# A change to a kernel

A Trainium2 kernel in raw Bass. Each change is traced through the code before it is run; then its result is given, and at the end why.

## The inputs

From the reference program:

~~~python
D_MODEL = 2048
BATCH = 1
SEQ = 2048
DEPTH = 1
CHUNK = 64
MEM_TOKENS = 256
MIX_WIDTH = D_MODEL
A_HEAD_DIM = 64
A_WIDTH = MIX_WIDTH // 2
A_HEADS = A_WIDTH // A_HEAD_DIM
A_KV_HEADS = max(1, A_HEADS // 8)
A_GROUP = A_HEADS // A_KV_HEADS
A_KV_WIDTH = A_KV_HEADS * A_HEAD_DIM
WINDOW = 128
WINDOW_CHUNKS = WINDOW // CHUNK
A_KEYS = WINDOW_CHUNKS * CHUNK
CONV_WIDTH = MIX_WIDTH // 4
CONV_TAPS = 3
MEM_HEADS = 4
MEM_WIDTH = MIX_WIDTH - A_WIDTH - CONV_WIDTH
MEM_HEAD_DIM = MEM_WIDTH // MEM_HEADS
N_BUCKETS = 32
MAX_DISTANCE = WINDOW
EPS = 1e-6
SPLIT_SIZES = (A_WIDTH, A_KV_WIDTH, A_KV_WIDTH, A_WIDTH,
               CONV_WIDTH, CONV_WIDTH, CONV_WIDTH, CONV_WIDTH,
               MEM_WIDTH, MEM_WIDTH)
IN_WIDTH = sum(SPLIT_SIZES)
kernel_name = "hymba_style_swa_sink_shortconv_memxattn_layer"
_drawn_inputs = setup_inputs
def setup_inputs(seed: int = 0) -> dict:
    key = jax.random.key(seed)
    ks = jax.random.split(key, 16)
    f32 = jnp.float32
    x = jax.random.normal(ks[0], (BATCH, SEQ, D_MODEL), f32)
    mem = jax.random.normal(ks[1], (BATCH, MEM_TOKENS, D_MODEL), f32)
    ln_gain = 1.0 + 0.02 * jax.random.normal(ks[2], (DEPTH, D_MODEL), f32)
    w_in = jax.random.normal(ks[3], (DEPTH, D_MODEL, IN_WIDTH), f32) * D_MODEL ** -0.5
    q_norm_a = 1.0 + 0.02 * jax.random.normal(ks[4], (DEPTH, A_HEAD_DIM), f32)
    k_norm_a = 1.0 + 0.02 * jax.random.normal(ks[5], (DEPTH, A_HEAD_DIM), f32)
    sinks = 0.5 * jax.random.normal(ks[6], (DEPTH, A_HEADS), f32)
    conv_w = jax.random.normal(ks[7], (DEPTH, CONV_TAPS, CONV_WIDTH), f32) * CONV_TAPS ** -0.5
    mem_ln_gain = 1.0 + 0.02 * jax.random.normal(ks[8], (DEPTH, D_MODEL), f32)
    w_mem_kv = jax.random.normal(ks[9], (DEPTH, D_MODEL, 2 * MEM_WIDTH), f32) * D_MODEL ** -0.5
    q_norm_m = 1.0 + 0.02 * jax.random.normal(ks[10], (DEPTH, MEM_HEAD_DIM), f32)
    k_norm_m = 1.0 + 0.02 * jax.random.normal(ks[11], (DEPTH, MEM_HEAD_DIM), f32)
    w_out = jax.random.normal(ks[12], (DEPTH, MIX_WIDTH, D_MODEL), f32) * MIX_WIDTH ** -0.5
    rel_bias = 0.5 * jax.random.normal(ks[13], (N_BUCKETS, A_HEADS), f32)
    return {"x": x, "mem": mem, "ln_gain": ln_gain, "w_in": w_in,
            "q_norm_a": q_norm_a, "k_norm_a": k_norm_a, "sinks": sinks, "conv_w": conv_w,
            "mem_ln_gain": mem_ln_gain, "w_mem_kv": w_mem_kv, "q_norm_m": q_norm_m,
            "k_norm_m": k_norm_m, "w_out": w_out, "rel_bias": rel_bias}
def setup_inputs(seed=0):
    import zlib
    import numpy as np
    out = dict(_drawn_inputs(seed))
    spreads = {}
    factors = {'ln_gain': 4.698,
     'q_norm_a': 57.51,
     'k_norm_a': 49.679,
     'sinks': 8.0,
     'mem_ln_gain': 41.3,
     'q_norm_m': 40.006,
     'k_norm_m': 40.375,
     'rel_bias': 8.0}
    for name, (base, spread) in spreads.items():
        noise = np.random.default_rng([zlib.crc32(name.encode()), seed]).standard_normal(out[name].shape)
        drawn = base * np.exp(spread * noise) if base else spread * noise
        out[name] = __import__('jax').numpy.asarray(drawn.astype(out[name].dtype))
    for name, factor in factors.items():
        out[name] = (out[name] * factor).astype(out[name].dtype)
    return out
~~~

## The kernel

This version passes the check below. Parts that the changes do not touch are left out, as marked.

~~~python
import itertools
import math
from contextlib import ExitStack
import numpy as np
import concourse.bass as bass
from concourse import mybir
F32 = mybir.dt.float32
F32R = mybir.dt.float32r
ALU = mybir.AluOpType
ACT = mybir.ActivationFunctionType
AX = mybir.AxisListType
P = 128
D = 2048
SEQ = 2048
MEM = 256
A_HEAD, A_KV = 64, 2
CHUNK = 64
KEYS = 2 * CHUNK
# ... lines 19 to 22 left out
TOK = 512
GROUPS = SEQ // TOK
KT = D // P
TT = TOK // P
CHUNKS = TOK // CHUNK
SLOT = 1024
HALF = SLOT // 2
KV_SLOTS, SB_SLOTS = 4, 8
Q_A, KV_A, G_A, B_C, C_C, X_C, G_C, Q_M, G_M = 0, 1024, 1280, 2304, 2816, 3328, 3840, 4352, 4864
TOKEN_BLOCKS = ("KV", "QA0", "QA1", "QM")
BLOCKS = ["KV", "QA0", "QA1", "QM", "C", "X", "B"]
# ... lines 34 to 37 left out
USES = len(BLOCKS)
MEM_USES = 2
MEM_DONE = 2
DONE = 3 * USES
# ... lines 42 to 53 left out
UNIT_AT = {17 + 2 * c: ("A", 0, c) for c in range(8)}
UNIT_AT.update({33 + 2 * c: ("A", 1, c) for c in range(8)})
UNIT_AT.update({34 + 2 * n: ("M", n // 2, n % 2) for n in range(8)})
UNIT_SLOTS = sorted(UNIT_AT)
UNIT = [UNIT_AT[s] for s in UNIT_SLOTS]
UNITS = len(UNIT)
LOCAL = [8 * a + c if kind == "A" else None for kind, a, c in UNIT]
LOCAL_UNITS = 2 * CHUNKS
LAST_LOCAL = max(u for u in range(UNITS) if UNIT[u][0] == "A")
FIRST_OF = {0: 0, 1: UNIT.index(("A", 1, 0)), 2: UNIT.index(("M", 0, 0))}
SCORES_AT = {s: u for u, s in enumerate(UNIT_SLOTS)}
MOVE_POS = {GROUP_SLOTS * g + s + 6: (g, u) for g in range(GROUPS) for s, u in SCORES_AT.items()}
# ... lines 66 to 71 stand in the diff
_s = 0
for _j, _b in enumerate(BLOCKS):
    _s += KV_SLOTS if _b == "KV" else SB_SLOTS
    LAST_SLOT[_s - 1] = (_j, _b)
# ... lines 76 to 86 left out
REL = KEYS + CHUNK - 1
ROW = REL + 1
PRODUCTS = (("A11", "B11"), ("S2", "T2"), ("A12", "B21"), ("S3", "T3"), ("S1", "T1"), ("A22", "T4"),
# ... lines 90 to 92 left out
HALF_K = KT // 2
PRODUCT_SLOTS = 4
PAIR_SLOTS = len(PRODUCTS) * PRODUCT_SLOTS
# ... lines 96 to 107 stand in the diff
X_RSQRT_AT = {4: 0, 7: 1, 10: 2, 13: 3}
X_SCALE_AT = {5: 0, 8: 1, 10: 2, 14: 3}
# ... lines 110 to 118 left out
LAST_LOAD_POS = {51: ("low", 0), 53: ("top", 1), 55: ("low", 2), 57: ("low", 1), 58: ("low", 3)}
HALF_LOAD_AT = {(0, 6): 0, (0, 12): 5, (0, 15): 4, (0, 18): 1, (0, 22): 2, (0, 26): 7, (1, 2): 6,
# ... lines 121 to 131 stand in the diff
def bucket_one_hot():
    rel = np.arange(REL) - (KEYS - 1)
# ... lines 134 to 140 left out
def program(nc, x, mem, ln_gain, w_in, q_norm_a, k_norm_a, sinks, conv_w, mem_ln_gain, w_mem_kv,
# ... lines 142 to 146 left out
    with ctx:
        def sb(name, shape, dt=F32):
            return ctx.enter_context(nc.sbuf_tensor(name, shape, dt))
        def bank(name, shape):
            return ctx.enter_context(nc.psum_tensor(name, shape, F32))
        def sem(name):
            return ctx.enter_context(nc.semaphore(name))
# ... lines 154 to 156 left out
        ungated = nc.alloc_sbuf_tensor_at("ungated", [P, KT, TOK], F32, offset=mix_at)
        early = nc.alloc_sbuf_tensor_at("early", [P, KT, TOK], F32, offset=mix_at + KT * TOK * 4)
# ... lines 159 to 200 left out
        vecs = sb("vecs", [P, VECS])
        mem_gain, gain = vecs[:, MEM_GAIN:MEM_GAIN + KT], vecs[:, GAIN:GAIN + KT]
# ... lines 203 to 209 stand in the diff
        neg_sink = sb("neg_sink", [P, 8])
        prev_mask = sb("prev_mask", [P, 1])
# ... lines 212 to 216 left out
        k_mean = sb("k_mean", [P, 8])
        k_scale = sb("k_scale", [P, 8])
# ... lines 219 to 237 stand in the diff
        vecs_ready = sem("vecs_ready")
        c_dma = sem("c_dma")
        c_pool = sem("c_pool")
        c_dve = sem("c_dve")
# ... lines 242 to 249 left out
        dense_done = sem("dense_done")
        bank_free = [sem(f"bank_free{b}") for b in range(4)]
# ... lines 252 to 280 left out
        q_squared = sem("q_squared")
# ... lines 282 to 285 left out
        biased = sem("biased")
# ... lines 287 to 290 left out
        exped = sem("exped")
        denom_ready = sem("denom_ready")
        inverted = sem("inverted")
        probs_ready = sem("probs_ready")
        turned = sem("turned")
        moved = [sem(f"moved{i}") for i in range(2)]
        probs_t_ready = sem("probs_t_ready")
        valued = sem("valued")
# ... lines 299 to 304 stand in the diff
        half_in = [sem(f"half_in{n}") for n in range(8)]
        x_gained = sem("x_gained")
# ... lines 307 to 318 left out
        sums_read = sem("sums_read")
        stage_in = sem("stage_in")
        resid_added = sem("resid_added")
        stored = {c: sem(f"stored_{c}") for c in ("c11", "c12", "c21", "c22")}
        block = ctx.enter_context(nc.Block())
        OUT_DONE = GROUPS * 3 * USES + MEM_DONE
        def product_stands(eng, r, i, t):
# ... lines 326 to 328 left out
            else:
                eng.wait_ge(half_used, 2 * (OUT_BASE + PRODUCT_SLOTS * (n + 1)))
# ... lines 331 to 334 left out
        def gating(r):
            return r % 4 < 2
# ... lines 337 to 371 left out
        def reads_of(r):
            return sum(READS_A_PAIR - 4 * gating(n) for n in range(r))
        def reads_in(r, i):
            return 4 * (i - (gating(r) and i > 2))
# ... lines 376 to 379 left out
        def sums_to(j):
            per_pair = 2 * PRODUCT_SLOTS * 3
            r, at = j // PAIR_SLOTS, j % PAIR_SLOTS
            done = sum(2 for a in range(at + 1) if PRODUCTS[a // PRODUCT_SLOTS][0] in ("S3", "S1", "S4"))
            return per_pair * r + done
# ... lines 385 to 387 left out
        def sums_stand(eng, done, b, slots):
            if b < 3:
# ... lines 390 to 396 stand in the diff
        def q_blocks(kind):
            return slice(12, 16) if kind == 2 else slice(4 * kind, 4 * kind + 4)
        def flat(rows, kind):
            return rows[:, q_blocks(kind), :].rearrange("p b t -> p (b t)")
        def mem_query(i, head):
            return flat(early, 2).rearrange("p (i h x) -> p i h x", i=4, h=M_HEADS)[:, i, head, :]
        def a_query(a, c, p):
            rows = slice(64 * (p // 2), 64 * (p // 2) + 64)
            return flat(early, a).rearrange("p (i t x) -> p i t x", i=4, t=TT)[
# ... lines 406 to 412 left out
        def regions_scored(eng, g, kq):
            if kq == 0:
                eng.wait_ge(scored, g * UNITS + 8)
            elif kq == 1:
                eng.wait_ge(scored, g * UNITS + LAST_LOCAL + 1)
            elif kq == 2:
                eng.wait_ge(conv_step, (g + 1) * CONV_STEPS)
            else:
                eng.wait_ge(scored, g * UNITS + UNITS)
# ... lines 422 to 428 left out
        def top_load(eng, kq):
            eng.wait_ge(h_stored, 16 * TT * GROUPS)
# ... lines 431 to 451 left out
        def _(sp):
            def weights(slot_mod, count, first, src):
                if not first:
                    sp.wait_ge(lo_ready, 2 * (count - 3))
                sp.dma_start(raw[:, slot_mod, :].rearrange("p (j c) -> p j c", c=src.shape[1]),
# ... lines 457 to 462 stand in the diff
            def store_queries(g, kind):
                sp.wait_ge(q_turned, g * 3 + kind + 1)
                sp.wait_ge(q_in[kind], 16 * g)
                sp.dma_start(q_rows[kind].rearrange("i (c j) x -> (i c) (j x)", j=4),
                             flat(ungated, kind)).then_inc(q_out[kind], 16)
            def load_queries(g, kind):
                sp.wait_ge(q_out[kind], 16 * (g + 1))
                sp.dma_start(flat(early, kind).rearrange("p (i x) -> p i x", i=4),
# ... lines 471 to 474 left out
            def vec(row, n, src):
                sp.dma_start(vec_rows[row:row + n, :], src).then_inc(vecs_in, 16)
# ... lines 477 to 482 left out
            for i, src in enumerate((q_norm_a, k_norm_a)):
                sp.dma_start(vec_rows[NORMS + i:NORMS + i + 1, :].rearrange("o (h d) -> o h d", h=2),
                             src.unsqueeze(1).broadcast_to([1, 2, A_HEAD])).then_inc(vecs_in, 16)
# ... lines 486 to 491 left out
            sp.dma_start(rel_tab[:, :], rel_bias).then_inc(c_dma, 16)
            sp.dma_start(sink[:, :], sinks).then_inc(c_dma, 16)
            sp.dma_start(gain_of[:, :], gain_rows).then_inc(c_dma, 16)
            for s in range(4, MEM_SLOTS):
                if s in FIRST_X_LOAD_AT:
                    tile = FIRST_X_LOAD_AT[s]
                    sp.dma_start(first_rows(2 + tile), rows_in(x, tile)).then_inc(first_in[tile], 16)
                if s == BIAS_IN_AT:
                    sp.wait_ge(bias_out, 16)
# ... lines 501 to 560 left out
        def _(pool):
# ... lines 562 to 587 left out
            def t_sum(g, n, first):
                done = 4 * (SB_SLOTS * g + n)
# ... lines 590 to 630 left out
            def add_resid(r, to, t, made, loaded):
                pool.wait_ge(sums_read, reads_of(r) + made)
                pool.wait_ge(stage_in, 64 * nth_pair(r) + loaded)
                nc.gpsimd.tensor_tensor(to[:, t, :], to[:, t, :], stage[:, t, :],
                                        ALU.add).then_inc(resid_added, 1)
            def mix(r, block, first, end):
                quarter, rows = gated_rows(r, block)
                gates = {"c11": stage, "c22": u3, "c21": p1, "c12": u2}[block]
                if first == 0:
                    pool.wait_ge(half_in[quarter + 4 * (block[1] == "2")], 16 * (r // 4) + 16)
                for t in range(first, end):
                    pool.wait_ge(silu_ready, 16 * nth_pair(r) + MIXED_COUNT[block] + t + 1)
                    to = rows[:, 4 * quarter + t, :]
                    nc.gpsimd.tensor_tensor(to, gates[:, t, :], to, ALU.mult).then_inc(mixed, 1)
            for j in range(OUT_SLOTS):
                if j + 2 < OUT_SLOTS:
# ... lines 647 to 653 stand in the diff
                    continue
                if at in (9, 10):
# ... lines 656 to 664 left out
        def _(act):
# ... lines 666 to 672 left out
            for b in (2, 3):
                act.sem_inc(bank_free[b], MEM_USES)
# ... lines 675 to 682 left out
            def x_load(g, n):
# ... lines 684 to 688 left out
                if n == 1:
                    act.wait_ge(rows_stored, 64 * g)
# ... lines 691 to 709 left out
            def x_scale_of(g, n):
                act.wait_ge(x_rstd, 2 + TT + g * TT + n + 1)
                act.wait_ge(x_squares, 2 + TT + g * TT + n + 1)
                nc.scalar.activation(x_bufs[n % 2], x_bufs[n % 2], ACT.Copy,
                                     scale=x_scale[:, 0:1]).then_inc(x_scaled, 1)
# ... lines 715 to 753 left out
            def rows_store(g, quarter):
                if quarter == 2:
                    for b in range(4):
                        act.wait_ge(bank_free[b], (g + 1) * USES + MEM_USES)
                else:
                    act.wait_ge(o_ready, g * UNITS + {0: 8, 1: LAST_LOCAL + 1, 3: UNITS}[quarter] + 1)
                act.dma_start(half_rows[4 * quarter:4 * quarter + 4, :, TOK * g:TOK * g + TOK]
                              .rearrange("b p t -> p b t"),
                              ungated[:, 4 * quarter:4 * quarter + 4, :]).then_inc(rows_stored, 16)
# ... lines 763 to 777 left out
            def values_kv(g, slots):
                act.wait_ge(valued, g * UNITS + 1)
# ... lines 780 to 790 left out
            def evacuate(j, name, g, slots):
                done = g * DONE + MEM_DONE + 3 * j
                if name == "KV":
                    values_kv(g, slots)
                elif name in TOKEN_BLOCKS:
                    rows = early[:, q_blocks(j - 1), :]
                    if name == "QM":
                        act.wait_ge(h_stored, 16 * TT * (g + 1))
                    for t in range(4):
# ... lines 800 to 816 stand in the diff
                    nc.scalar.activation(ungated[:, 8 + b, :], early[:, 8 + b, :], ACT.Copy,
                                         scale=taps[:, 2, b:b + 1]).then_inc(conv_first, 1)
            def softmax_exp(g, u):
                U = g * UNITS + u
                if UNIT[u][0] == "M":
                    act.wait_ge(shifted, U + 1)
                    act.wait_ge(turned, U + 1)
                    for h in range(2):
                        e = nc.scalar.activation(probs[:, u % 2, 256 * h:256 * h + 256],
                                                 ps_t[:, 256 * h:256 * h + 256], ACT.Exp,
                                                 bias=shift[:, h:h + 1],
# ... lines 828 to 834 stand in the diff
                                                 accum_out=total[:, p:p + 1])
                e.then_inc(exped, 1)
            def probs_high(g, u):
                U = g * UNITS + u
                act.wait_ge(moved[u % 2], g * 768 + (u // 2) * 64 + 64)
                if LOCAL[u]:
                    act.wait_ge(valued, g * UNITS + LOCAL.index(LOCAL[u] - 1) + 2)
                else:
                    act.wait_ge(valued, g * UNITS + 1)
                nc.scalar.activation(pt_hi[:, :], probs_t[:, u % 2, :, :].rearrange("p a q -> p (a q)"),
                                     ACT.Copy).then_inc(pt_high, 1)
            def attention_out(g, u):
                U = g * UNITS + u
                act.wait_ge(valued, U + 2)
# ... lines 849 to 871 left out
            for s in range(MEM_SLOTS):
                if s == SB_SLOTS - 1:
                    act.wait_ge(x_rstd, 2)
                    for m in range(2):
                        act.wait_ge(half_used, 2 * SB_SLOTS) if m else act.wait_ge(dense_done, 1)
                        nc.scalar.activation(stage[:, 2 + m, :], acc[m][:, :], ACT.Copy,
                                             scale=mem_scale[:, m:m + 1]).then_inc(bank_free[m], 1)
# ... lines 879 to 900 left out
            def a_high(j, h):
# ... lines 902 to 921 left out
                else:
                    act.wait_ge(t_stored, 16 * SB_SLOTS * GROUPS)
                if j in (2, 3):
                    act.wait_ge(o_ready, GROUPS * UNITS + 1)
                nc.scalar.activation(in_32s(a_parts(j, h)[0]), a_source(j, h),
                                     ACT.Copy).then_inc(a_hi_ready, 1)
            for g in range(GROUPS):
                base = g * GROUP_SLOTS + MEM_SLOTS
                last = g == GROUPS - 1
                for s in range(GROUP_SLOTS):
# ... lines 932 to 940 left out
                    if s in LAST_SLOT:
                        evacuate(*LAST_SLOT[s], g, base + s + 1)
# ... lines 943 to 952 stand in the diff
                        t_load(g, T_LOAD_AT[s])
# ... lines 954 to 964 left out
                    if not last and s in H_LOAD_AT:
# ... lines 966 to 973 stand in the diff
                gp = nth_pair(r)
                if block == "c11":
# ... lines 976 to 980 left out
                for t in range(TT):
# ... lines 982 to 985 left out
                    else:
                        i = {"c22": 4, "c21": 5, "c12": 6}[block]
                        act.wait_ge(sums_read, reads_of(r) + reads_in(r, i) - 4 + t + 1)
# ... lines 989 to 993 left out
            for j in range(OUT_SLOTS):
                r, at = j // PAIR_SLOTS, j % PAIR_SLOTS
                n = nth_pair(r)
                if at == 1 and r and not gating(r - 1):
                    act.wait_ge(sums_read, reads_of(r))
                    act.dma_start(rows_of(out, r - 1, 0, 1), u2[:, :, :]).then_inc(stored["c12"], 16)
# ... lines 1000 to 1031 left out
                if at == 14:
                    act.wait_ge(sums_read, reads_of(r) + 8)
                    act.dma_start(rows_of(out, r, 0, 0), stage[:, :, :]).then_inc(stored["c11"], 16)
                if at == 16:
                    act.wait_ge(stored["c11"], 16 * n + 16)
                    act.dma_start(stage[:, :, :], rows_of(x, r, 1, 1)).then_inc(stage_in, 16)
                if at == 20:
                    act.wait_ge(resid_added, 12 * n + 8)
                    act.dma_start(stage[:, :, :], rows_of(x, r, 1, 0)).then_inc(stage_in, 16)
# ... lines 1041 to 1047 stand in the diff
                act.wait_ge(sums_read, reads_of(PAIRS) - TT + t + 1)
                rows, cols = out_block(PAIRS - 1, 0, 1)
                act.dma_start(out[rows, cols].rearrange("(t p) c -> t p c", p=P)[t], u2[:, t, :]
                              ).then_inc(stored["c12"], 16)
            for c in ("c11", "c21", "c22"):
                act.wait_ge(stored[c], 16 * PAIRS // 2)
            act.wait_ge(stored["c12"], 16 * (PAIRS // 2 - 1 + TT))
        @block.vector
        def _(dve):
            dve.sem_inc(x_flipped, 1)
            nc.vector.memset(keys[:, :, :], 0.0).then_inc(c_dve, 1)
            nc.vector.memset(v_carry[:, :], 0.0).then_inc(c_dve, 1)
            nc.vector.memset(carry[:, :, :], 0.0).then_inc(c_dve, 1)
            nc.vector.memset(prev_mask[:, :], MASKED).then_inc(unmasked, 1)
            dve.wait_ge(c_dve, 3)
            def first_mean(tile):
# ... lines 1064 to 1066 left out
                nc.vector.tensor_scalar(x_mean[:, 1:2], x_sq[:, 0:1], 1.0 / D, EPS,
                                        ALU.mult, ALU.add).then_inc(x_meaned, 1)
            def first_scale(tile):
                dve.wait_ge(x_rstd, tile + 1)
                rows = first_rows(tile)
                nc.vector.tensor_scalar(rows, rows, x_scale[:, 0:1], None,
                                        ALU.mult).then_inc(x_scaled, 1)
# ... lines 1074 to 1090 left out
            def x_mean_of(g, n):
                dve.wait_ge(x_squares, 2 + TT + g * TT + n + 1)
                nc.vector.tensor_scalar(x_mean[:, 1:2], x_sq[:, 0:1], 1.0 / D, EPS,
                                        ALU.mult, ALU.add).then_inc(x_meaned, 1)
# ... lines 1095 to 1155 left out
            def query_means(g, kind):
                n = QCOLS[kind]
                dve.wait_ge(q_squared, g * 3 + kind + 1)
                nc.vector.tensor_reduce(
                    q_sq[:, 0:n], ungated[:, q_blocks(kind), :].rearrange(
                        "p t (h d) -> p (t h) d", h=n // 4), AX.X, ALU.add).then_inc(q_summed, 1)
                dve.wait_ge(q_summed, g * 3 + kind + 1)
                nc.vector.tensor_scalar(q_mean[:, 0:n], q_sq[:, 0:n], n / 4 / 512, EPS,
                                        ALU.mult, ALU.add).then_inc(q_meaned, 1)
# ... lines 1165 to 1186 left out
            def probs_low(g, u):
                dve.wait_ge(pt_high, g * LOCAL_UNITS + LOCAL[u] + 1)
                nc.vector.tensor_tensor(pt_lo[:, :],
                                        probs_t[:, u % 2, :, :].rearrange("p a q -> p (a q)"),
                                        pt_hi[:, :].bitcast(F32), ALU.subtract).then_inc(probs_t_ready, 1)
            def attention_sum(g, u):
                dve.wait_ge(o_low, g * LOCAL_UNITS + LOCAL[u] + 1)
                a, c = UNIT[u][1:]
                hi = ps_o[0:64, :].rearrange("p (b h e q) -> p h b e q", b=4, h=2, e=2)
                for h in range(2):
                    o = ungated[64 * h:64 * h + 64, 4 * a:4 * a + 4, CHUNK * c:CHUNK * c + CHUNK
                                ].rearrange("p b (e q) -> p b e q", e=2)
# ... lines 1199 to 1204 stand in the diff
                    conv_block(g, CONV_UNIT[s])
            def softmax(g, u):
                U = g * UNITS + u
                kind, a, c = UNIT[u]
                dve.wait_ge(scored, U + 1)
                pb = probs[:, u % 2, :]
                if kind == "M":
                    n, w = 2, 256
                    nc.vector.tensor_reduce(shift[:, 0:2],
# ... lines 1214 to 1222 stand in the diff
                        last = nc.vector.tensor_tensor(
                            pb[:, 256 * half:256 * half + 256], pair_bank(2 * half)[:, 0:256],
                            bias[:, 4 * a + 2 * half:4 * a + 2 * half + 2, :].rearrange(
                                "p b k -> p (b k)"), ALU.add)
                    last.then_inc(biased, 1)
                    dve.wait_ge(biased, A + 1)
                    if c == 0:
                        dve.wait_ge(unmasked, min(g, 1) + 1)
                        prev = pb.rearrange("p (b k) -> p b k", b=4)[:, :, 0:CHUNK]
# ... lines 1232 to 1259 stand in the diff
                    ).then_inc(turned, 1)
            def conv_block(g, b):
                u, y = early[:, 8 + b, :], ungated[:, 8 + b, :]
                done = g * CONV_STEPS + 2 * b
                def link(ins, n):
                    ins.then_inc(conv_step, 1)
                    dve.wait_ge(conv_step, done + n)
                dve.wait_ge(conv_first, 4 * g + b + 1)
                link(nc.vector.scalar_tensor_tensor(
                    out=y[:, 1:], in0=u[:, 0:TOK - 1], scalar=taps[:, 1, b:b + 1], in1=y[:, 1:],
                    op0=ALU.mult, op1=ALU.add), 1)
# ... lines 1271 to 1290 stand in the diff
                    values_low(g, slots)
                elif name == "X":
                    dve.wait_ge(h_stored, 16 * TT * (g + 1))
                    for b in range(4):
                        dve.wait_ge(bank_free[b], g * USES + MEM_USES + j)
                        sums_stand(dve, done, b, slots)
                        nc.vector.tensor_tensor(early[:, 8 + b, :], acc[b][:, :],
                                                ungated[:, 8 + b, :], ALU.mult
                                                ).then_inc(bank_free[b], 1)
                elif name == "B":
                    for b in range(4):
                        sums_stand(dve, done, b, slots)
                        y = ungated[:, 8 + b, :]
                        nc.vector.tensor_tensor(y, acc[b][:, :], y, ALU.mult).then_inc(bank_free[b], 1)
# ... lines 1305 to 1318 left out
            for i, width in enumerate((A_HEAD, M_HEAD)):
                nc.vector.scalar_tensor_tensor(
                    out=key_gain[:, i:i + 1], in0=norm_in[:, 2 * i:2 * i + 1],
                    scalar=width ** -0.5, in1=norm_in[:, 2 * i + 1:2 * i + 2],
                    op0=ALU.mult, op1=ALU.mult).then_inc(c_dve, 1)
            dve.wait_ge(c_dve, 5)
            def mem_raw():
                for m in range(2):
                    dve.wait_ge(bank_free[m], 1)
# ... lines 1328 to 1338 left out
            for half in range(2):
                dve.wait_ge(k_turned, half + 1)
                nc.vector.tensor_scalar(mem_k[:, :, P * half:P * half + P],
                                        (ps_o if half == 0 else ps_z)[:, :].rearrange(
                                            "p (h k) -> p h k", h=4),
                                        key_gain[:, 1:2], None, ALU.mult).then_inc(mem_ready, 1)
            for k in range(FIRST_TURNS[K_TURN_MEM][-1] + 1, KT):
                first_low(k)
# ... lines 1347 to 1353 stand in the diff
                name, k = PRODUCTS[i][0], 2 * s + h
                s2 = a_tile(r, "low", k)
                if name == "S3":
                    ins = (a_tile(r, "low", HALF_K + k), s2, ALU.subtract)
                elif name == "S1":
                    ins = (a_tile(r, "top", k), s2, ALU.add)
                elif name == "S4":
                    if gating(r):
# ... lines 1362 to 1364 left out
                    ins = (a_tile(r, "top", HALF_K + k), s2, ALU.subtract)
# ... lines 1366 to 1369 left out
                nc.vector.tensor_tensor(in_32s(s_sum[:, h, :]), *ins).then_inc(s_made, 1)
# ... lines 1371 to 1375 left out
            def s2_tiles(r, n):
                k0 = 2 * k_order(r, 1)[n]
                if gating(r):
                    for kq in (k0 // 4, 2 + k0 // 4):
                        dve.wait_ge(low_in[kq], 16 * (r // 4) + 16)
                    dve.wait_ge(top_in[k0 // 4], 16 * (r // 4) + 16)
                else:
                    dve.wait_ge(mixed, 32 * (r // 4) + (24 if k0 >= 4 else 28))
                for k in (k0, k0 + 1):
                    low = a_tile(r, "low", k)
                    nc.vector.tensor_tensor(low, low, a_tile(r, "top", k),
                                            ALU.subtract).then_inc(s2_step, 1)
                for k in (k0, k0 + 1):
                    low = a_tile(r, "low", k)
                    dve.wait_ge(s2_step, 16 * (r // 2) + 4 * n + (k - k0) + 1)
                    nc.vector.tensor_tensor(low, low, a_tile(r, "low", HALF_K + k),
                                            ALU.add).then_inc(s2_step, 1)
            def combine(r, i):
                out_to, addend = {1: (u2, p1), 2: (stage, stage), 3: (u3, p1), 4: (u3, u3), 5: (p1, p1),
                                  6: (u2, u2)}[i]
                if i == 1:
                    dve.wait_ge(p1_kept, 4 * r + 4)
                    buffer_free(dve, r, "c12")
                elif i == 3:
                    buffer_free(dve, r, "c22")
                elif not gating(r):
                    if i == 2:
                        dve.wait_ge(stage_in, 64 * nth_pair(r) + 32)
                    elif i == 4:
                        dve.wait_ge(resid_added, 12 * nth_pair(r) + 8)
                    elif i == 5:
                        dve.wait_ge(resid_added, 12 * nth_pair(r) + 12)
                for t in range(TT):
                    product_stands(dve, r, i, t)
                    nc.vector.tensor_tensor(out_to[:, t, :], product_banks(r, i)[t][:, :],
                                            addend[:, t, :], ALU.add).then_inc(sums_read, 1)
            for g in range(GROUPS):
                base = g * GROUP_SLOTS + MEM_SLOTS
                last = g == GROUPS - 1
                for s in range(GROUP_SLOTS):
# ... lines 1416 to 1418 left out
                    if s in LAST_SLOT:
                        evacuate(*LAST_SLOT[s], g, base + s + 1)
                    if s == KV_SLOTS:
                        def kv_raw():
                            dve.wait_ge(v_hi, g * 4 + 4)
                        key_means(stage[:, 2, :], stage[:, 3, :], A_HEAD, g + 2, kv_raw)
# ... lines 1425 to 1433 stand in the diff
                        turn_probs(g, SCORES_AT[s])
# ... lines 1435 to 1452 left out
            for j in range(OUT_SLOTS):
                r, at = j // PAIR_SLOTS, j % PAIR_SLOTS
                if at in COMBINE_AT and (j or at):
                    i = COMBINE_AT[at]
                    if i != 2 or not gating(r):
                        combine(r - (i == 6), i)
                if j + 2 < OUT_SLOTS:
                    for h in range(2):
# ... lines 1461 to 1468 stand in the diff
            pe.sem_inc(turned, 2)
            pe.sem_inc(valued, 1)
# ... lines 1471 to 1482 left out
            def feature_slot(s, par, count, uses):
                edge_slot = s == 0 or s == SB_SLOTS - 1
                pe.wait_ge(lo_ready, 2 * count + (2 if edge_slot else 1))
                for h, kk, b in in_order(1, 4, edge_slot):
                    if s == 0 and h == 0:
                        pe.wait_ge(bank_free[b], uses)
# ... lines 1489 to 1498 left out
            def token_slot(s, slots, par, count, uses, hi, lo, tiles):
# ... lines 1500 to 1504 left out
                for h, kk, t in in_order(inner, tiles, edge_slot):
                    if s == 0 and uses is not None and h == kk == 0:
                        pe.wait_ge(bank_free[t], uses)
# ... lines 1508 to 1549 left out
            def before_product(r, i, t):
                if i == 2:
                    pe.wait_ge(p1_kept, 4 * r + t + 1)
                elif i > 2:
                    if i == 4 and gating(r):
                        pe.wait_ge(silu_ready, 16 * nth_pair(r) + t + 1)
                    else:
                        pe.wait_ge(sums_read, reads_of(r) + (reads_in(r, i - 2) - 4) + t + 1)
                elif r:
# ... lines 1559 to 1565 stand in the diff
                    pe.wait_ge(bank_free[t], GROUPS * USES + MEM_USES)
            def mem_turn(quad):
# ... lines 1568 to 1582 left out
            def scores(g, u):
                U = g * UNITS + u
                kind, a, c = UNIT[u]
                which = 2 if kind == "M" else a
                if u == FIRST_OF[which]:
                    pe.wait_ge(q_in[which], 16 * (g + 1))
                    if which == 0:
                        pe.wait_ge(k_ready, g * 2 + 2)
# ... lines 1591 to 1606 stand in the diff
                                                a_query(a, c, p),
                                                keys[rows, a, CHUNK * c:CHUNK * c + KEYS],
                                                start=True, stop=True)
                last.then_inc(scored, 1)
            def values(g, u):
                U = g * UNITS + u
                kind, a, c = UNIT[u]
                if kind == "M":
                    pe.wait_ge(moved[u % 2], g * 768 + (u // 2) * 64 + 64)
                else:
                    pe.wait_ge(probs_t_ready, g * LOCAL_UNITS + LOCAL[u] + 2)
# ... lines 1618 to 1627 left out
                else:
                    if LOCAL[u] == 0:
# ... lines 1630 to 1632 left out
                    last = nc.tensor.matmul(ps_o[:, :], v, pt_lo[:, :], start=False, stop=True)
                last.then_inc(valued, 1)
# ... lines 1635 to 1641 stand in the diff
                last.then_inc(k_turned, 1)
            for quad in range(4):
# ... lines 1644 to 1726 left out
~~~

## The check

Each version is built for the chip and then run in the instruction-level simulator with its race detector on. The run must end, and the outputs must be finite and agree with the reference within bounds. A version can fail by a data race, a semaphore race, a deadlock, NaN or inf, wrong values, a read of memory that it has not written, or a refusal by the build. The simulator fills memory that was never written with NaN and refuses most reads of bytes that still belong to an earlier tile.

## Change 1, to the kernel above

~~~diff
--- before.py
+++ after.py
@@ -66,6 +66,7 @@
 SPLIT_AT = {s + 2: u for s, u in SCORES_AT.items() if UNIT[u][0] == "A"}
 VALUES_AT = {s + 3: u for s, u in SCORES_AT.items()}
 CONV_FIRST_AT = 44
+EDGES_AT = 8
 CONV_UNIT = {45: 0, 47: 1}
 CONV_AT = {49: 2, 50: 3}
 LAST_SLOT = {}
@@ -96,12 +97,15 @@
 PAIRS = 8
 GATE_COLUMNS = ((G_A, G_A + 512), (G_C, G_M))
 OUT_SLOTS = PAIRS * PAIR_SLOTS
-COMBINE_AT = {8: 1, 13: 2, 16: 3, 20: 4, 24: 5, 0: 6}
+COMBINE_AT = {8: 1, 13: 2, 20: 4, 0: 6}
+COMBINE_LATE_AT = {17: 3, 25: 5}
 READS_A_PAIR = 4 * (len(PRODUCTS) - 1)
-SILU_AT = {12: "c11", 21: "c22", 25: "c21"}
+SILU_AT = {12: "c11", 21: "c22", 26: "c21"}
 MIX_AT = {13: ("c11", 0, 2), 14: ("c11", 2, 4), 21: ("c22", 0, 3), 22: ("c22", 3, 4),
-          26: ("c21", 0, 2), 27: ("c21", 2, 4)}
-LAST_SILU_AT, LAST_MIX_AT = 1, {2: (0, 2), 3: (2, 4)}
+          27: ("c21", 0, 2)}
+LAST_SILU_AT = 1
+LAST_MIX_AT = {0: ("c21", 2, 4), 2: ("c12", 0, 2), 3: ("c12", 2, 4)}
+S2_EARLY_AT = 27
 MIXED_COUNT = {"c11": 0, "c22": 4, "c21": 8, "c12": 12}
 X_LOAD_AT = {1: 0, 4: 1, 7: 2, 10: 3}
 X_SQUARE_AT = {3: 0, 6: 1, 9: 2, 12: 3}
@@ -121,11 +125,11 @@
                 (1, 6): 3}
 X_HALF_LOAD_AT = {(2, 4): 0, (2, 6): 1, (2, 8): 2, (2, 23): 3, (3, 4): 4, (3, 6): 5, (3, 8): 6,
                   (3, 23): 7}
-T_LOAD_AT = {7: 0, 11: 1, 16: 2, 21: 3, 27: 4, 33: 5, 38: 6, 43: 7}
-T_SUM_AT = {8: (0, 0), 9: (0, 2), 13: (1, 0), 14: (1, 2), 17: (2, 0), 18: (2, 2), 22: (3, 0), 23: (3, 2),
+T_LOAD_AT = {7: 0, 11: 1, 18: 2, 23: 3, 27: 4, 33: 5, 38: 6, 43: 7}
+T_SUM_AT = {8: (0, 0), 9: (0, 2), 15: (1, 0), 16: (1, 2), 20: (2, 0), 21: (2, 2), 24: (3, 0), 25: (3, 2),
             29: (4, 0), 30: (4, 2), 34: (5, 0), 35: (5, 2), 39: (6, 0), 40: (6, 2), 44: (7, 0),
             45: (7, 2)}
-T_STORE_AT = {10: 0, 15: 1, 19: 2, 25: 3, 31: 4, 36: 5, 41: 6, 47: 7}
+T_STORE_AT = {10: 0, 17: 1, 22: 2, 26: 3, 31: 4, 36: 5, 41: 6, 47: 7}
 ROWS_STORE_AT = {36: 0}
 ROWS_STORE_NEXT = {1: (1, 3, 2)}
 ROWS_STORE_LATE = {4: 1, 5: 3, 6: 2}
@@ -203,7 +207,8 @@
         taps = vecs[:, TAPS:TAPS + 12].rearrange("p (t b) -> p t b", t=3)
         norm_in = vecs[:, NORMS:NORMS + 4]
         carry = sb("carry", [P, 4, 2])
-        edge = sb("edge", [P, 3, 4])
+        edge = sb("edge", [P, 4, 2])
+        edge_of = sb("edge_of", [P, 4])
         gain_of = sb("gain_of", [P, 4 * KT])
         key_gain = sb("key_gain", [P, 2])
         sink = sb("sink", [P, 8])
@@ -219,19 +224,18 @@
         q_sq = sb("q_sq", [P, 32])
         q_mean = sb("q_mean", [P, 32])
         q_scale = sb("q_scale", [P, 32])
-        neg_max = sb("neg_max", [P, 4])
         shift = sb("shift", [P, 4])
         sink_in = sb("sink_in", [P, 4])
-        sink_exp = sb("sink_exp", [P, 4])
         total = sb("total", [P, 4])
         denom = sb("denom", [P, 4])
-        inverse = sb("inverse", [P, 4])
         rel_tab = sb("rel_tab", [BUCKETS, 16])
         acc = [bank(f"acc{b}", [P, 512]) for b in range(4)]
         ps_s = bank("ps_s", [P, 512])
         ps_t = bank("ps_t", [P, 512])
         ps_o = bank("ps_o", [P, 512])
         ps_z = bank("ps_z", [P, 512])
+        inverse, neg_max = ps_z[:, 256:260], ps_z[:, 260:264]
+        sink_exp, sink_p = ps_z[:, 264:268], ps_z[:, 268:276]
         mem_gain_in = sem("mem_gain_in")
         vecs_in = sem("vecs_in")
         vecs_turned = sem("vecs_turned")
@@ -299,6 +303,7 @@
         o_ready = sem("o_ready")
         conv_first = sem("conv_first")
         conv_step = sem("conv_step")
+        edge_step = sem("edge_step")
         silu_ready = sem("silu_ready")
         mixed = sem("mixed")
         rows_stored = sem("rows_stored")
@@ -390,7 +395,7 @@
                 eng.wait_ge(dense_done, done + b + 1)
             else:
                 eng.wait_ge(half_used, 2 * slots)
-        CONV_STEPS = 2 * 4 + 4
+        CONV_STEPS = 2 * 4 + 2
         PAIR_ORDER = (0, 2, 1, 3)
         def pair_bank(p):
             return ps_s if p < 2 else ps_z
@@ -457,6 +462,8 @@
                              src.rearrange("(j p) c -> p j c", p=P)).then_inc(raw_in[slot_mod], 16)
             def move_probs(g, u):
                 sp.wait_ge(turned, g * UNITS + u + 3)
+                if g or u >= 2:
+                    sp.wait_ge(valued, g * UNITS + u)
                 for i in range(4):
                     sp.dma_start(probs_t[:, u % 2, i, :], blocks_t[32 * i:32 * i + 32, u % 2, :, :]
                                  ).then_inc(moved[u % 2], 16)
@@ -647,7 +654,7 @@
                     low((j + 2) % 4, OUT_BASE + j + 2)
                 r, at = j // PAIR_SLOTS, j % PAIR_SLOTS
                 if r and gating(r - 1) and at in LAST_MIX_AT:
-                    mix(r - 1, "c12", *LAST_MIX_AT[at])
+                    mix(r - 1, *LAST_MIX_AT[at])
                 if gating(r):
                     if at in MIX_AT:
                         mix(r, *MIX_AT[at])
@@ -800,17 +807,19 @@
                         sums_stand(act, done, t, slots)
                         nc.scalar.activation(rows[:, t, :], acc[t][:, :],
                                              ACT.Copy).then_inc(bank_free[t], 1)
-                    for t in range(4):
-                        act.wait_ge(bank_free[t], g * USES + MEM_USES + j + 1)
-                    act.wait_ge(rows_stored, 64 * g)
-                    nc.scalar.activation(flat(ungated, j - 1), flat(early, j - 1),
-                                         ACT.Square).then_inc(q_squared, 1)
                 elif name == "C":
                     act.wait_ge(x_flipped, (g + 1) * TT + 1)
                     for b in range(4):
                         sums_stand(act, done, b, slots)
                         nc.scalar.activation(ungated[:, 8 + b, :], acc[b][:, :],
                                              ACT.Copy).then_inc(bank_free[b], 1)
+            def query_squares(j, name, g):
+                if name in TOKEN_BLOCKS and name != "KV":
+                    for t in range(4):
+                        act.wait_ge(bank_free[t], g * USES + MEM_USES + j + 1)
+                    act.wait_ge(rows_stored, 64 * g)
+                    nc.scalar.activation(flat(ungated, j - 1), flat(early, j - 1),
+                                         ACT.Square).then_inc(q_squared, 1)
             def conv_latest_tap(g):
                 for b in range(4):
                     act.wait_ge(bank_free[b], g * USES + MEM_USES + 6)
@@ -828,7 +837,7 @@
                                                  accum_out=total[:, h:h + 1])
                 else:
                     act.wait_ge(sink_ready, g * LOCAL_UNITS + LOCAL[u] + 1)
-                    nc.scalar.activation(sink_exp[:, :], sink_in[:, :], ACT.Exp)
+                    nc.scalar.activation(sink_exp, sink_in[:, :], ACT.Exp)
                     for p in range(4):
                         s = probs[:, u % 2, P * p:P * p + P]
                         e = nc.scalar.activation(s, s, ACT.Exp, bias=shift[:, p:p + 1],
@@ -943,10 +952,14 @@
                     if s == CONV_FIRST_AT:
                         conv_latest_tap(g)
                     high((s + 2) % 4, base + s + 2)
+                    if s in LAST_SLOT:
+                        query_squares(*LAST_SLOT[s], g)
                     if s in VALUES_AT:
                         attention_out(g, VALUES_AT[s])
                     if s in SPLIT_AT:
                         probs_high(g, SPLIT_AT[s])
+                    if s in X_SCALE_AT:
+                        x_scale_of(g, X_SCALE_AT[s])
                     if s in T_STORE_AT:
                         t_store(g, T_STORE_AT[s])
                     if s in T_LOAD_AT:
@@ -966,8 +979,6 @@
                         h_load(act, g, H_LOAD_AT[s])
                     if s in SCORES_AT:
                         softmax_exp(g, SCORES_AT[s])
-                    if s in X_SCALE_AT:
-                        x_scale_of(g, X_SCALE_AT[s])
                     if s in X_SQUARE_AT:
                         x_square(g, X_SQUARE_AT[s])
             def gate_silu(r, block):
@@ -1041,7 +1052,7 @@
                 if at == 21:
                     act.wait_ge(sums_read, reads_of(r) + 16)
                     act.dma_start(rows_of(out, r, 1, 1), u3[:, :, :]).then_inc(stored["c22"], 16)
-                if at == 25:
+                if at == 27:
                     act.wait_ge(sums_read, reads_of(r) + 20)
                     act.dma_start(rows_of(out, r, 1, 0), p1[:, :, :]).then_inc(stored["c21"], 16)
             for t in range(TT):
@@ -1199,6 +1210,8 @@
                     last = nc.vector.tensor_tensor(o, hi[:, h], o, ALU.add)
                 last.then_inc(o_ready, 1)
             def beside_exp(g, s):
+                if s in SPLIT_AT:
+                    probs_low(g, SPLIT_AT[s])
                 if s in Q_TURN_UNIT:
                     turn_queries(g, *Q_TURN_UNIT[s])
                 if s in CONV_UNIT:
@@ -1214,9 +1227,10 @@
                                             ps_t[:, :].rearrange("p (h k) -> p h k", h=2), AX.X,
                                             ALU.max, negate=True).then_inc(shifted, 1)
                     dve.wait_ge(exped, U + 2)
-                    nc.vector.reciprocal(inverse[:, 0:2], total[:, 0:2]).then_inc(inverted, 1)
+                    inv = ps_t[:, 0:2]
+                    nc.vector.reciprocal(inv, total[:, 0:2]).then_inc(inverted, 1)
                 else:
-                    n, w = 4, KEYS
+                    n, w, inv = 4, KEYS, inverse
                     A = g * LOCAL_UNITS + LOCAL[u]
                     dve.wait_ge(turned, U + 1)
                     for half in range(2):
@@ -1232,28 +1246,28 @@
                         nc.vector.tensor_scalar(prev, prev, prev_mask[:, 0:1], None,
                                                 ALU.add).then_inc(masked, 1)
                         dve.wait_ge(masked, g * 2 + a + 1)
-                    nc.vector.tensor_reduce(neg_max[:, :], pb.rearrange("p (b k) -> p b k", b=4),
+                    nc.vector.tensor_reduce(neg_max, pb.rearrange("p (b k) -> p b k", b=4),
                                             AX.X, ALU.max, negate=True).then_inc(maxed, 1)
                     dve.wait_ge(maxed, A + 1)
-                    nc.vector.tensor_tensor(shift[:, :], neg_max[:, :],
+                    nc.vector.tensor_tensor(shift[:, :], neg_max,
                                             neg_sink[:, 4 * a:4 * a + 4], ALU.min).then_inc(shifted, 1)
                     dve.wait_ge(shifted, U + 1)
-                    nc.vector.tensor_tensor(sink_in[:, :], sink[:, 4 * a:4 * a + 4], shift[:, :],
+                    nc.vector.tensor_tensor(sink_in[:, :], sink_p[:, 4 * a:4 * a + 4], shift[:, :],
                                             ALU.add).then_inc(sink_ready, 1)
                     beside_exp(g, UNIT_SLOTS[u])
                     dve.wait_ge(exped, U + 2)
-                    nc.vector.tensor_tensor(denom[:, :], total[:, :], sink_exp[:, :],
+                    nc.vector.tensor_tensor(denom[:, :], total[:, :], sink_exp,
                                             ALU.add).then_inc(denom_ready, 1)
                     dve.wait_ge(denom_ready, A + 1)
-                    nc.vector.reciprocal(inverse[:, :], denom[:, :]).then_inc(inverted, 1)
+                    nc.vector.reciprocal(inverse, denom[:, :]).then_inc(inverted, 1)
                 dve.wait_ge(inverted, U + 1)
                 pv = pb.rearrange("p (b k) -> p b k", b=n)
-                nc.vector.tensor_tensor(pv, pv, inverse[:, 0:n].unsqueeze(2).broadcast_to([P, n, w]),
+                nc.vector.tensor_tensor(pv, pv, inv.unsqueeze(2).broadcast_to([P, n, w]),
                                         ALU.mult).then_inc(probs_ready, 1)
             def turn_probs(g, u):
                 dve.wait_ge(probs_ready, g * UNITS + u + 1)
                 if g or u >= 2:
-                    dve.wait_ge(valued, g * UNITS + u)
+                    dve.wait_ge(moved[u % 2], g * 768 + (u // 2) * 64)
                 nc.vector.transpose(
                     blocks_t[:, u % 2, :, :].rearrange("p j (b a) -> p j b a", b=4),
                     probs[:, u % 2, :].rearrange("p (b c j) -> p j b c", b=4, j=4)
@@ -1271,20 +1285,23 @@
                 link(nc.vector.scalar_tensor_tensor(
                     out=y[:, 2:], in0=u[:, 0:TOK - 2], scalar=taps[:, 0, b:b + 1], in1=y[:, 2:],
                     op0=ALU.mult, op1=ALU.add), 2)
+            def edge_products(g):
+                dve.wait_ge(conv_step, g * CONV_STEPS)
+                nc.vector.tensor_tensor(edge[:, :, 1], taps[:, 0, :], carry[:, :, 1],
+                                        ALU.mult).then_inc(edge_step, 1)
+                nc.vector.tensor_tensor(edge[:, :, 0], taps[:, 1, :], carry[:, :, 1],
+                                        ALU.mult).then_inc(edge_step, 1)
+                nc.vector.tensor_tensor(edge_of[:, :], taps[:, 0, :], carry[:, :, 0],
+                                        ALU.mult).then_inc(edge_step, 1)
+                dve.wait_ge(edge_step, 4 * g + 3)
+                nc.vector.tensor_tensor(edge[:, :, 0], edge[:, :, 0], edge_of[:, :],
+                                        ALU.add).then_inc(edge_step, 1)
             def conv_edges(g):
-                y = ungated[:, 8:12, :]
-                done = g * CONV_STEPS + 8
-                def link(ins, n):
-                    ins.then_inc(conv_step, 1)
-                    dve.wait_ge(conv_step, done + n)
-                nc.vector.tensor_tensor(edge[:, 0, :], taps[:, 1, :], carry[:, :, 1], ALU.mult)
-                nc.vector.tensor_tensor(edge[:, 1, :], taps[:, 0, :], carry[:, :, 0], ALU.mult)
-                link(nc.vector.tensor_tensor(edge[:, 2, :], taps[:, 0, :], carry[:, :, 1],
-                                             ALU.mult), 1)
-                nc.vector.tensor_tensor(y[:, :, 1], y[:, :, 1], edge[:, 2, :], ALU.add)
-                link(nc.vector.tensor_tensor(y[:, :, 0], y[:, :, 0], edge[:, 0, :], ALU.add), 2)
-                link(nc.vector.tensor_tensor(y[:, :, 0], y[:, :, 0], edge[:, 1, :], ALU.add), 3)
-                link(nc.vector.tensor_copy(carry[:, :, :], early[:, 8:12, TOK - 2:TOK]), 4)
+                y = ungated[:, 8:12, 0:2]
+                dve.wait_ge(edge_step, 4 * g + 4)
+                nc.vector.tensor_tensor(y, y, edge[:, :, :], ALU.add).then_inc(conv_step, 1)
+                nc.vector.tensor_copy(carry[:, :, :], early[:, 8:12, TOK - 2:TOK]).then_inc(conv_step, 1)
+                dve.wait_ge(conv_step, (g + 1) * CONV_STEPS)
             def evacuate(j, name, g, slots):
                 done = g * DONE + MEM_DONE + 3 * j
                 if name == "KV":
@@ -1347,7 +1364,8 @@
             dve.wait_ge(c_dma, 64)
             nc.vector.tensor_scalar(neg_sink[:, :], sink[:, :], -1.0, None,
                                     ALU.mult).then_inc(c_dve, 1)
-            dve.wait_ge(c_dve, 6)
+            nc.vector.tensor_copy(sink_p, sink[:, :]).then_inc(c_dve, 1)
+            dve.wait_ge(c_dve, 7)
             dve.wait_ge(bias_in, 16 * BIAS_LOADS)
             def a_sum(j, h):
                 r, i, s = j // PAIR_SLOTS, j % PAIR_SLOTS // PRODUCT_SLOTS, j % PRODUCT_SLOTS
@@ -1425,9 +1443,11 @@
                         key_scale(stage[:, 2, :], 8, A_HEAD, g + 2)
                     if s == K_TURN_SLOT:
                         keys_in(g)
+                    if s == EDGES_AT:
+                        edge_products(g)
                     if s in VALUES_AT and UNIT[VALUES_AT[s]][0] == "A":
                         attention_sum(g, VALUES_AT[s])
-                    if s in SPLIT_AT:
+                    if s in SPLIT_AT and s not in SCORES_AT:
                         probs_low(g, SPLIT_AT[s])
                     if s in SCORES_AT:
                         softmax(g, SCORES_AT[s])
@@ -1461,8 +1481,12 @@
                         a_sum(j + 2, h)
                     for h in range(2):
                         a_low(j + 2, h)
-                if r % 2 == 0 and 1 <= at <= PRODUCT_SLOTS:
+                if at in COMBINE_LATE_AT:
+                    combine(r, COMBINE_LATE_AT[at])
+                if r % 2 == 0 and (2 - gating(r)) <= at <= PRODUCT_SLOTS:
                     s2_tiles(r, at - 1)
+                if r % 4 == 1 and at == S2_EARLY_AT:
+                    s2_tiles(r + 1, 0)
             combine(PAIRS - 1, 6)
         @block.tensor
         def _(pe):
@@ -1559,7 +1583,7 @@
                     pe.wait_ge(sums_read, reads_of(r - 1) + reads_in(r - 1, 5 + i) - 4 + t + 1)
                 elif i == 0:
                     if t < 3:
-                        pe.wait_ge(exped, GROUPS * UNITS + 1)
+                        pe.wait_ge(probs_ready, GROUPS * UNITS)
                     else:
                         pe.wait_ge(o_ready, GROUPS * UNITS + 1)
                 else:
@@ -1591,16 +1615,20 @@
                     if which == 2:
                         pe.wait_ge(mem_ready, 2)
                 if kind == "M":
-                    if (a, c) == (0, 0):
-                        pe.wait_ge(exped, g * UNITS + 1)
-                    else:
-                        pe.wait_ge(exped, g * UNITS + UNIT.index(("M", (2 * a + c - 1) // 2, 1 - c)) + 2)
+                    if (a, c) != (0, 0):
+                        pe.wait_ge(probs_ready,
+                                   g * UNITS + UNIT.index(("M", (2 * a + c - 1) // 2, 1 - c)) + 1)
+                    elif g:
+                        pe.wait_ge(probs_ready, g * UNITS)
                     for h in range(2):
                         head = 2 * c + h
                         last = nc.tensor.matmul(ps_t[:, 256 * h:256 * h + 256], mem_query(a, head),
                                                 mem_k[:, head, :], start=True, stop=True)
                 else:
-                    pe.wait_ge(biased, g * LOCAL_UNITS + LOCAL[u])
+                    if LOCAL[u]:
+                        pe.wait_ge(probs_ready, g * UNITS + LOCAL.index(LOCAL[u] - 1) + 1)
+                    elif g:
+                        pe.wait_ge(probs_ready, (g - 1) * UNITS + LAST_LOCAL + 1)
                     for p in PAIR_ORDER:
                         rows = slice(64 * (p // 2), 64 * (p // 2) + 64)
                         last = nc.tensor.matmul(pair_bank(p)[:, P * (p % 2):P * (p % 2) + P],
@@ -1635,7 +1663,8 @@
             def turn_keys(g):
                 pe.wait_ge(k_normed, g + 2)
                 pe.wait_ge(x_free, 8 + KT)
-                pe.wait_ge(exped, g * UNITS + 1)
+                if g:
+                    pe.wait_ge(probs_ready, g * UNITS)
                 for t in range(TT):
                     last = nc.tensor.transpose(ps_t[:, P * t:P * t + P],
                                                stage[:, 2, P * t:P * t + P], ident[:, :])
~~~

### Trace

1. Hunks in order.
- Tables: adds `EDGES_AT = 8`. `COMBINE_AT` loses products 3 and 5 to `COMBINE_LATE_AT`. `SILU_AT`, `MIX_AT`, `LAST_MIX_AT` and the `T_*` slots move, and `S2_EARLY_AT` is new.
- SBUF: `edge` becomes [P,4,2] and `edge_of` is new. `neg_max`, `sink_exp` and `inverse` leave SBUF for `ps_z` columns 256:268, and `sink_p` takes 268:276.
- New semaphore `edge_step`. `CONV_STEPS` goes from 12 to 10.
- SP: `move_probs` also waits on `valued`.
- Pool: the last mix takes its block from the table.
- ACT: `query_squares` is split from `evacuate`, `x_scale_of` runs earlier in its slot, and the c21 store moves to 27.
- DVE: `probs_low` enters `beside_exp`, the M inverse lives in `ps_t[:, 0:2]`, `turn_probs` waits on `moved`, `edge_products` is added, `sink_p` is copied, and the combines and S2 move.
- PE: score banks, key turning and the first product wait on `probs_ready`.

2. Operand legality. The Trainium skill states that a VectorE instruction may take only one tensor input from PSUM. `shift` takes `neg_max` (PSUM) and `neg_sink` (SBUF). `sink_in` takes `sink_p` and `shift`, `denom` takes `total` and `sink_exp`, and the scaling takes `pv` and `inv`. Each has one PSUM input. All outputs there are F32, the bank is 512 columns wide, and 276 fits.

3. Does `start=True` destroy `sink_p`? Local scores write `pair_bank(p)[:, P * (p % 2):...]`, so columns 0 to 255. The skill says `first_mm` clears bits over the bank but leaves the data. ACT and DVE writes do not depend on the bits. Columns 256:276 survive.

4. Who writes whole `ps_z` after the copy? The memory keys are read from it by `(ps_o if half == 0 else ps_z)`, earlier on DVE than `tensor_copy(sink_p, ...)`. The remaining `first_low` calls also precede the copy. The copy follows `c_dma` 64 and is followed by a wait of `c_dve` 7: three memsets, two key gains, `neg_sink`, then the copy. Seven agrees. Some PE uses of the bank in the preamble are left out.

5. Bank conflict on `ps_z`. For local unit n, PE finishes (`scored`), then DVE bias-adds, reduces and writes `sink_in`. ACT writes `sink_exp` after `sink_ready`, and DVE returns only after `exped`. In between, `beside_exp` reads `probs_t`, queries and conv rows, none of them in this bank. PE's next local scores wait for `LOCAL.index(LOCAL[u] - 1) + 1`, the preceding local unit's `probs_ready`, which is after the last read of `inverse`. At g=1, u=0 the wait is `LAST_LOCAL + 1` = 23, since units 0 to 23 end with an M at slot 48. At g=0, u=0 no wait remains, but `q_in` needs `q_turned`, which follows the preamble on DVE.

6. `ps_t` for M. `inv` is written after `exped >= U + 2`, so both Exp reads are complete. The next M waits on the previous M's `probs_ready`: for (0,1) the index of (M,0,0) plus 1, for (1,0) that of (M,0,1) plus 1. `turn_keys` at g waits g*24, all prior units. The first M of a group follows `k_ready` through unit 0 as well. The first output product waits `probs_ready` 96, which covers three banks, and `o_ready` covers the fourth.

7. `move_probs`. `valued` begins at 1, so `valued >= gU + u` means unit u-2 has been consumed, which is the previous owner of `probs_t[:, u % 2]`. u=2 needs 2, unit 0. u=23 needs 23, unit 21. At g=1, u=0 the need is 24, unit 22, the same parity. The buffer is safe.

8. `turn_probs` overwrites `blocks_t[:, u % 2]`, whose reader is the move of u-2. Its wait `g * 768 + (u // 2) * 64` counts 12 moves of 64 per parity and group. u=2 needs 64, and g=1, u=1 needs 768. Full counts are awaited. The next increments need this very transpose, so no foreign DMA can meet the wait.

9. Does `probs_low` inside softmax close a cycle? Take slot 35. DVE emits `sink_in`, then waits for `pt_high` of the slot-33 unit. ACT does `probs_high` in slot 35 before `softmax_exp`. It needs that unit's move, which needs values of the slot-31 unit, PE slot 34. That needs `probs_low` from DVE slot 33. Dependencies run backwards in slots. The SP move stands at position s+6, while ACT at s+2 needs raw rows only to s+4. No cycle appears.

10. Is any `probs_low` lost or doubled? `SPLIT_AT` slots are 19 to 49, odd. Slots 19 to 47 hold A scores, where `beside_exp` runs. 49 goes through `s not in SCORES_AT`. Whether `beside_exp` is called elsewhere is left out.

11. Edges. y[0] needs tap1*carry1 + tap0*carry0, and y[1] needs tap0*carry1. `edge[:, :, 0]` and `edge[:, :, 1]` hold exactly these. Four `edge_step` increments per group match 4g+3 and 4g+4. `edge_products(g)` waits for g*10, after the last carry copy, and the carry copy waits for all the products. Conv blocks give 8 steps and the edges 2, so 10 matches.

12. ACT moves. `query_squares` keeps its four `bank_free` waits and the `rows_stored` wait. `x_scale_of` at slot 10 shares the slot with `X_RSQRT_AT[10]`. If that call sits in the lines between `t_load` and `softmax_exp`, ACT would wait on itself, but the place of the call is left out. The verdict cannot rest on it.

13. T slots. The chains are load 11, sums 15/16, store 17; load 18, sums 20/21, store 22; load 23, sums 24/25, store 26; load 27. Order is kept, and the last sum before each store sits one slot earlier.

14. Output phase. Product 3 ends at slot 15. Its late combine at 17 precedes product 5 at PE slot 20, which waits `reads_in(r, 3)`. Product 5 is combined at 25 late, before next product 0 at 28. The DVE order of combines stays 3, 4, 5, 6, so `sums_read` counts hold. Silu c21 at 26 follows, mixes run at 27 and next 0, and c12 at 2 and 3 keeps the `mixed` order.

15. S2. For r=2 and 6 the tile n=0 runs at slot 27 of r=1 and 5, and the normal loop starts at `2 - gating(r)` = 2. Gating pairs 0 and 4 start at 1. Each tile is made once, `s2_step` stays in order, and its `mixed` wait is unchanged. If it needs 28, Pool reaches that at next 0 without needing DVE beyond its `a_low(j + 2)`, which was issued before.

16. Weighing. Printed counts all agree. The riskiest new access is the long-lived `sink_p` and scratch in `ps_z`, closed by the `probs_ready` wait in `scores` and by `first_mm` leaving data in place. The unprinted placement of the rsqrt call leaves some doubt of a deadlock. The forecast is a pass.

Verdict before the run: it passes the check (chance of passing: 78 in 100).

### Result

The version failed with a data race.

~~~text
RaceCondition: Single-core race (core 0)
READ(u3_55) without proper synchronization with prior op WRITE(u3_55) which is DVE instruction #1414, but this READ is only synchronized with DVE instructions through #1413.
Prior Instruction I-12852 : DVE TensorTensor wait:S[dense_done]>=96 out=[dt.float32@u3_55_set:[[2048, 128], [1, 512]]] in=[dt.float32@acc0_set:[[512, 128], [1, 512]], dt.float32@xt_set:[[2048, 128], [1, 512]]] op=AluOpType.add  update:S[sums_read]++1
Current Instruction I-12868 : DVE TensorTensor wait:S[dense_done]>=99 out=[dt.float32@u3_55_set:[[2048, 128], [1, 512]]] in=[dt.float32@ps_s_set:[[512, 128], [1, 512]], dt.float32@u3_55_set:[[2048, 128], [1, 512]]] op=AluOpType.add  update:S[sums_read]++1
~~~

## Trying a fix

The READ is `combine(0, 4)`, tile 0: `u3` is output and addend, and its `dense_done` wait is 99. The prior WRITE, DVE instruction #1414, is `combine(0, 3)`, tile 0, at wait 96. After 86 for the groups, three counts a product give 95 + 1 and 98 + 1. Formerly product 3 was combined at slot 16, before DVE made the operands of slots 18 and 19, so the end of product 4 implied that write. `COMBINE_LATE_AT = {17: 3, ...}` puts it after `a_low(j + 2)` for slot 19, and `dense_done` no longer covers it, hence "through #1413". Combine 4 has to wait for combine 3's `sums_read` count, `reads_of(r) + reads_in(r, 3)`. A wait there keeps the late slot. Combine 5's `p1` is covered: product 5 on PE waits for combine 3.

~~~diff
--- before.py
+++ after.py
@@ -1424,4 +1424,6 @@
                     elif i == 5:
                         dve.wait_ge(resid_added, 12 * nth_pair(r) + 12)
+                if i == 4:
+                    dve.wait_ge(sums_read, reads_of(r) + reads_in(r, 3))
                 for t in range(TT):
                     product_stands(dve, r, i, t)
~~~

The count is 8 for a gating pair and 12 otherwise, on top of `reads_of(r)`, and all of it comes from DVE instructions issued before the wait, so no deadlock can arise. All four writes of `u3` are then complete before combine 4. No space is added. The remaining risk is a second fault hidden behind this one, in the early S2 tiles at slot 27 or the late c21 mix and `p1` reuse, whose guards are partly left out. Chance of passing: 80 in 100.

The patched version passed the check.

The run confirms that combine 4 lacked a wait covering combine 3's writes of `u3`, and that none of the faults feared in the forecast stops the check; the patched version was not run on a chip. The patch cures the fault and keeps the late slot. In non-gating pairs the wait adds nothing, since `resid_added` already covers it. Tile 0 now waits for all four writes, where its own would do. Of the 86 counts that the text before the run gives to the groups, 84 are theirs and 2 come from `MEM_DONE`.

## Why change 1 failed

Issue order on the vector queue does not count as completion. In a gating pair product 4 starts on `silu_ready`, and no wait in `combine` covered combine 3's writes; before the change, the operands made after combine 3 carried the order.

The Trainium skill says the DRAIN does not make a same-engine read safe, but one intervening vector op removed the stale read. Three adds intervene at least, so only the checker likely objects.

The trace in hindsight. Step 14 went wrong: "The DVE order of combines stays 3, 4, 5, 6, so `sums_read` counts hold". It checked counts and tensor-engine bank reuse, and took queue order for completion order between two combines on one engine. It never asked which wait covers `u3`.

The printed code showed it. `4: (u3, u3)` reads what `3: (u3, p1)` writes. In `combine` a gating pair has no branch for `i == 4`. In `before_product`, `if i == 4 and gating(r)` replaces the `sums_read` wait by `silu_ready`. Non-gating pairs are covered by `resid_added`, whose `add_resid` waits on `sums_read`; the calls that give its counts are left out.

Step 9 blames the wrong wait, without effect on its result: the move of the slot-33 unit, unit 8, waits `valued >= g * UNITS + 8`, the values of unit 6, the slot-29 unit, which PE makes in slot 32. The values of the slot-31 unit are awaited by `probs_high` itself, through `LOCAL.index(LOCAL[u] - 1) + 2`.

Step 16's "Printed counts all agree" did not settle ordering. Its leftover doubt, a deadlock at slot 10, did not occur in the patched version, which leaves that slot alone.

To carry over. When an instruction moves later on the same vector queue, list each later instruction there that reads or overwrites its output, or overwrites its inputs. Find the semaphore chain that proves completion; one that ran through work formerly issued after it may now end just before it.
